# A change to a kernel

A Trainium2 kernel in raw Bass. Each change is traced through the code before it is run; then its result is given, and at the end why.

## The inputs

From the reference program:

~~~python
D_MODEL = 1024
BATCH = 1
SEQ = 512
DEPTH = 1
DEC_BATCH = 8
DEC_SEQ = 1
PAST_LEN = 512
PAGE_SIZE = 128
D_MIX = D_MODEL
H_A = 6
DK_A = 64
DV_A = 64
CHUNK_A = 64
H_B = 6
DK_B = 32
DV_B = 64
H_C = 4
DH_C = 64
DILATED_PAIRS = ((128, 1), (512, 4), (2048, 16))
QB_C = 128
QB_B = 128
N_GROUPS = 4
EXPERTS_PER_GROUP = 4
N_EXPERTS = N_GROUPS * EXPERTS_PER_GROUP
TOP_K_IN_GROUP = 2
D_FF_E = 512
PLE_DIM = 256
RMS_EPS = 1e-6
MASK_VALUE = -1e30
COL_SIZES = (H_A * DK_A, H_A * DK_A, H_A * DV_A, H_A * DV_A,
             H_B * 2 * DK_B, H_B * 2 * DK_B, H_B * DV_B,
             H_C * DH_C, H_C * DH_C, H_C * DH_C,
             H_C * DH_C, H_C * DH_C, H_C * DH_C,
             H_C * DH_C, H_C * DH_C, H_C * DH_C)
N_IN = 2 * H_A * DK_A + 2 * H_A * DV_A + 2 * H_B * 2 * DK_B + H_B * DV_B + 3 * len(DILATED_PAIRS) * H_C * DH_C
kernel_name = 'hybrid_hgrn2_diffattn_dilated_hmoe_step'
~~~

The reference program's inputs, by name, type and shape:

~~~text
x_prompt: float32 [1, 512, 1024]
x_sample: float32 [8, 1, 1024]
state_hgrn: float32 [1, 8, 6, 64, 64]
cache_k_diff: float32 [1, 40, 128, 6, 2, 32]
cache_v_diff: float32 [1, 40, 128, 6, 64]
cache_win128: float32 [1, 8, 128, 2, 4, 64]
cache_win512: float32 [1, 8, 512, 2, 4, 64]
cache_win2048: float32 [1, 8, 512, 2, 4, 64]
page_table: int32 [8, 4]
p_prompt: float32 [1, 1, 512, 256]
p_sample: float32 [1, 8, 1, 256]
norm_mix: float32 [1, 1024]
w_in: float32 [1, 1024, 4992]
hgrn_lb_logits: float32 [1, 384]
hgrn_norm: float32 [1, 64]
diff_lambda: float32 [1, 4, 32]
diff_norm: float32 [1, 64]
w_out: float32 [1, 1024, 1024]
norm_ffn: float32 [1, 1024]
router_group_w: float32 [1, 1024, 4]
router_group_b: float32 [1, 4]
router_expert_w: float32 [1, 1024, 16]
router_expert_b: float32 [1, 16]
moe_w_gate: float32 [1, 16, 1024, 512]
moe_w_up: float32 [1, 16, 1024, 512]
moe_w_down: float32 [1, 16, 512, 1024]
norm_ple: float32 [1, 1024]
ple_w_gate: float32 [1, 1024, 1024]
ple_w_proj: float32 [1, 256, 1024]
norm_final: float32 [1024]
~~~

## The kernel

This version passes the check below. Parts that the changes do not touch are left out, as marked.

~~~python
import numpy as np
import concourse.bass as bass
from concourse import mybir
from contextlib import ExitStack
F32 = mybir.dt.float32
BF16 = mybir.dt.bfloat16
I32 = mybir.dt.int32
U8 = mybir.dt.uint8
ALU = mybir.AluOpType
ACT = mybir.ActivationFunctionType
AX = mybir.AxisListType
P = 128
D = 1024
DC = D // P
SEQ = 512
NT = SEQ // P
NS = 8
NTOK = SEQ + NS
N_IN = 4992
# ... lines 20 to 33 left out
NE = 16
# ... lines 35 to 38 left out
MAXT = 2 * NE + 1
JOBS = (3, 3, 3, 4, 3, 3, 3, 3, 3, 2, 2, 2, 2, 2, 2, 2)
# ... lines 41 to 43 left out
RANK_AT = (0, 1, 2, 9, 3, 10, 4, 11, 5, 12, 6, 13, 7, 14, 8, 15)
STEP_JOBS = [JOBS[r] for r in RANK_AT]
BASE = [32 * sum(JOBS[:r]) for r in range(NE + 1)]
# ... lines 47 to 89 left out
    last = {sl: max(u for u in range(len(units)) if units[u][1] == sl) for sl in range(NSLAB)}
# ... lines 91 to 99 left out
    last, summed = unit_marks(units)
# ... lines 101 to 236 left out
def hybrid_kernel(nc, a, o):
    ctx = ExitStack()
    with ctx:
# ... lines 240 to 246 left out
        EXPERT = sb("EXPERT", [P, 2 * CAPW])
# ... lines 248 to 264 left out
        S = EXPERT[:, at0:at0 + SLAB].rearrange("p (c n) -> p c n", c=3)
# ... lines 266 to 279 left out
        dF_ = sb("dF", [P, 6 * SEQ])
        dF = dF_[:].rearrange("p (a c t) -> p a c t", a=2, c=3)
# ... lines 282 to 285 left out
        PT = sb("PT", [P, 2, SEQ])
# ... lines 287 to 295 left out
        gruns = sb("gruns", [P, DC])
        npage = sb("npage", [1, NS * PAGES], I32)
# ... lines 298 to 300 left out
        ps = ctx.enter_context(nc.psum_tensor("ps", [P, 8, 512], F32))
# ... lines 302 to 339 left out
        prodC = [dF_[0:96, b * 256:(b + 1) * 256] for b in range(6)]
        prodC += [EXPERT[0:96, 5 * D + k * 256:5 * D + (k + 1) * 256] for k in range(2)]
        prodD = xT[:].rearrange("p c t -> p (c t)")[:, DC * NTOK - NS * SLAB:].rearrange("p (b n) -> p b n", b=NS)
        ds = EXPERT[:, 2 * DC * SLAB + 12 * SEQ:2 * DC * SLAB + 12 * SEQ + NT * SLAB]
        hms = ds[0:96, 0:12]
        mB = ds[0:96, 16:24]
        hsel = ds[0:32, 32:36]
        mC = ds[0:32, 40:48]
        LD = ds[0:96, 48:56]
        LC = ds[0:32, 64:88].rearrange("p (g b) -> p g b", g=NG)
        st96 = ds[0:96, 96:104]
        st32 = ds[0:32, 112:120]
        anew = ds[0:8, 128:152]
        snd = ds[0:8, 160:172]
        snc = ds[0:8, 176:188].rearrange("p (g h) -> p g h", g=NG)
        MD = ds[0:8, 192:288]
        MC = ds[0:8, 288:384].rearrange("p (g b h) -> p g b h", g=NG, b=NS)
        dcst = ds[0:8, 768:768 + SLAB]
        names = """act_seq dve_seq pool_seq cload nload consts rstd_ok xn_ok xt_pe xt_ok gain_pe gain_ok unit_pe unit_ok outs
# ... lines 359 to 364 left out
            c_ok rank_pe rank_ok list_pe list_ok idxld past tab_rdy xg_idx mx_pe mx_ok sil_ok h_ok ht_pe ht_ok
            yc_ok comb_ok hn_e hn_ok hnt_pe hnt_ok  pg_pe pg_sig po_ok n4_e y_ok pleload  iot pp_t pp_c pp_m pp_o pload
            """.split()
        S_ = {n: sem(n) for n in names}
# ... lines 369 to 373 left out
        xgload = [sem(f"xgload{k}") for k in range(2)]
# ... lines 375 to 389 left out
        dflat = dF_[:]
        wflat = wk[:].rearrange("p a n -> p (a n)")
        xg = [PT[:].rearrange("p a n -> p (a n)"), dflat[:, D:2 * D]]
        xgT = [t_.rearrange("p (c t) -> p c t", c=DC) for t_ in (wflat[:, 2 * D:3 * D], samp_[:, N_IN - D:N_IN])]
# ... lines 394 to 396 left out
        Ub = [wflat[:, k * D:(k + 1) * D] for k in range(3)]
        Urow = [Ub[0], Ub[1], samp_[:, N_IN - D:N_IN], Ub[2], dflat[:, 10 * P:10 * P + D]]
        RT = [aflat[:, k * D:(k + 1) * D].rearrange("p (c t) -> p c t", c=DC) for k in range(4)]
        u2d = dram("u2d", [NTOK, D])
        q_d = dram("q_d", [NS, NQ])
        v_d = dram("v_d", [NS, SLAB])
        Yd = dram("Yd", [BASE[NE] + NE * 64, D])
        off = [0]
        def take(*shape, dt=F32):
            k = int(np.prod(shape))
            v_ = samp_[:, off[0]:off[0] + k]
            off[0] += k
            if dt != F32:
                v_ = v_.bitcast(dt)
            if len(shape) == 2:
                v_ = v_.rearrange("p (a b) -> p a b", a=shape[0])
            return v_
        T5 = NT + 1
        SEQ_T = (0, 1, NT, 2, 3)
        L = take(T5, 20)
        iti = take(P, dt=I32)
        iotaf = take(P)
        erow, jrow, xrow = iotaf[:, 0:NE], iotaf[:, 0:4], iotaf[:, 0:NE + 1]
        tokf, valid = take(T5), take(T5)
        toki = take(T5, dt=I32)
# ... lines 422 to 427 stand in the diff
        krev, key, rnk, capn, over = (take(NE) for _ in range(5))
        beats = take(NE, NE)
        okm = take(T5, NE)
        G = take(T5 * 5, 16).rearrange("p s (e f) -> p s e f", e=4)
        rs, cs = take(T5 * 5, 4), take(T5 * 5, 4)
        eq = [take(T5 * 5, 4) for _ in range(2)]
        ogv = take(T5, 4)
        O12, t12 = take(2 * T5, NE), take(2 * T5, NE)
        C = take(T5 * NE // 2, dt=BF16).rearrange("p (i e) -> p i e", i=T5)
        gm, gs, gw, e2, w1, w2 = (take(T5) for _ in range(6))
        t4 = take(T5, 4)
        m12, ek, rk, xk, qk, tk, mk = (take(2 * T5) for _ in range(7))
        q8 = take(2 * T5, 8)
        n8 = take(NE, 8)
        nx, incl, exc = (take(NE) for _ in range(3))
        hot = take(T5 * MAXT, dt=BF16).rearrange("p (m j) -> p m j", m=2 * T5)
        Tsel = take(2 * T5 * MAXT, dt=BF16).rearrange("p (m a j) -> p m a j", m=2 * T5, a=2)
        xcmp = take(NE + 1, NE)
        tabf = take(MAXT)
        tabi = take(MAXT, dt=I32)
        npf = take(2)
        npi = take(2, dt=I32)
# ... lines 450 to 455 stand in the diff
        z0 = 2 * BLOCK
        plp_ = EXPERT[:, z0:z0 + PC * D].rearrange("p (c n) -> p c n", c=PC)
        z0 += PC * D
        prow = [EXPERT[:, z0 + k * PLE:z0 + (k + 1) * PLE] for k in range(T5)]
        z0 += T5 * PLE
        pTt = [EXPERT[:, z0 + k * PLE:z0 + (k + 1) * PLE].rearrange("p (c t) -> p c t", c=PC) for k in range(2)]
        assert z0 + 2 * PLE <= 3 * BLOCK
        q0 = 3 * BLOCK
        nfin = EXPERT[:, q0:q0 + D]
        q0 += D
        hnT = [EXPERT[:, q0 + k * D:q0 + (k + 1) * D].rearrange("p (c t) -> p c t", c=DC) for k in range(2)]
        q0 += 2 * D
        sig = [EXPERT[:, q0 + k * D:q0 + (k + 1) * D] for k in range(2)]
        q0 += 2 * D
        pproj = [EXPERT[:, q0 + k * D:q0 + (k + 1) * D] for k in range(T5)]
        assert q0 + T5 * D <= 6 * BLOCK
        xflat = xT[:].rearrange("p c t -> p (c t)")
        assert off[0] <= N_IN - D
        PTf = PT[:].rearrange("p a n -> p (a n)")
        ybuf = [[aflat[:, k * D:(k + 1) * D] for k in range(2)], [aflat[:, (2 + k) * D:(3 + k) * D] for k in range(2)]]
        UNITS = projection_units()
        NU = len(UNITS)
        LASTU, SUMU = unit_marks(UNITS)
        STEPS = schedule(UNITS)
        QSL = SLAB // 4
# ... lines 481 to 504 left out
        assert all(j == 2 for j in STEP_JOBS[3::2])
        def phases(upto):
            return sum(1 + (j > 2) for j in STEP_JOBS[:upto])
        def phases_in(b, upto):
            return sum(1 + (STEP_JOBS[t] > 2) for t in range(b, upto, 2))
        PHASES = [(t, half) for t in range(STATIC) for half in range(1 + (STEP_JOBS[t] > 2))]
# ... lines 511 to 517 left out
        def width(p):
            step, half = PHASES[p]
            return 256 if half and STEP_JOBS[step] == 3 else 512
        PH1 = phases_in(1, STATIC)
        def stores(step):
            return {2: 2, 3: 6, 4: 4}[STEP_JOBS[step]]
# ... lines 524 to 527 left out
        def f2(ap, n):
            return ap.unsqueeze(2).to_broadcast([ap.shape[0], ap.shape[1], n])
        def f3(ap, n):
            return ap.unsqueeze(3).to_broadcast([ap.shape[0], ap.shape[1], ap.shape[2], n])
# ... lines 532 to 534 left out
        def _(sp):
# ... lines 536 to 584 left out
            def cached(b, kv):
# ... lines 586 to 595 left out
                for j in range(PAGES):
                    page = sp.value_load(npage[0:1, b * PAGES + j:b * PAGES + j + 1], min_val=0, max_val=NPOOL - 1)
                    sp.dma_start(kpage[buf][:, j, :].unsqueeze(1),
                                 pool_[bass.ds(page, 1)].rearrange("o t n -> t o n")).then_inc(ld, 16)
# ... lines 600 to 641 left out
            def load(step, kind, e):
                sp.dma_start(SLOT[slot(step, kind)].rearrange("p (e s n) -> p e s n", e=1, s=(1, 1, 2)[kind]),
                             wsrc[kind][:, e:e + 1] if isinstance(e, int) else wsrc[kind][:, bass.ds(e, 1)]
# ... lines 645 to 655 left out
            for p, i in enumerate(SEQ_T):
                sp.wait_ge(S_["u_ok"], p + 1)
                sp.dma_start(u2d[i * P:i * P + tile_rows(i), :], Urow[p][0:tile_rows(i), :]).then_inc(S_["u_st"], 16)
# ... lines 659 to 674 left out
            with sp.Fori(0, nloop) as i:
                e = sp.value_load(tabi[0:1, bass.ds(i + STATIC, 1)], min_val=0, max_val=NE - 1)
# ... lines 677 to 699 left out
        def _(pool):
            n = [0]
            def seq(ins):
                n[0] += 1
                ins.then_inc(S_["pool_seq"], 1)
                pool.wait_ge(S_["pool_seq"], n[0])
# ... lines 706 to 714 left out
            dist = iT[:, 0, 0:P].bitcast(I32)
            rowi = iT[:, 0, P:2 * P].bitcast(I32)
            coli = iT[:, 0, 2 * P:3 * P].bitcast(I32)
# ... lines 718 to 728 left out
            pool.wait_ge(S_["consts"], 5)
            pool.wait_ge(S_["tab_ok"], 1)
            own = mres[:].rearrange("p (a n) -> p a n", a=2)
            g.affine_select(out=own, in_=own, compare_op=ALU.is_ge, fill=NEG, base=0,
                            pattern=[[0, 2], [-1, P]], channel_multiplier=1).then_inc(S_["consts"], 1)
            pool.dma_start(Yd[BASE[NE]:].rearrange("(j p) n -> p j n", p=P),
                           PT[:].rearrange("p a n -> p (a n)").unsqueeze(1).to_broadcast([P, NE // 2, D])
                           ).then_inc(S_["idxld"], 16)
            for b in range(NS):
                kp, kd, q = kpage[b % 2], kdil[b % 2], qrep[b % 2]
                pool.wait_ge(kvload[b % 2], 16 * (KPER + 1) * (b // 2 + 1))
                g.tensor_tensor(kp, kp, q[:, 0:SLAB].unsqueeze(1).to_broadcast([P, PAGES, SLAB]), ALU.mult)
                g.tensor_tensor(kd[:, 0:2], kd[:, 0:2], q[:, SLAB:SLAB + 512].rearrange("p (g n) -> p g n", g=2), ALU.mult)
                g.tensor_tensor(kd[0:32, 2], kd[0:32, 2], q[0:32, SLAB + 512:NQ], ALU.mult).then_inc(S_["bq_ok"], 1)
            pool.wait_ge(S_["bq_ok"], NS)
            g.memset(ADz, 0.0)
            g.memset(ACz, 0.0).then_inc(S_["bq_ok"], 1)
            pool.wait_ge(S_["dec_done"], 1)
            seq(g.iota(toki, pattern=[[P, T5]], base=0, channel_multiplier=1))
            seq(g.memset(tri, 1.0))
            seq(g.memset(onesb, 1.0))
            seq(g.affine_select(out=tri, in_=tri, compare_op=ALU.is_ge, fill=0.0, base=-1,
                                pattern=[[1, P]], channel_multiplier=-1))
            seq(g.iota(iti, pattern=[[1, P]], base=0, channel_multiplier=0))
            g.memset(L, 0.0).then_inc(S_["iot"], 1)
# ... lines 754 to 775 stand in the diff
            pool.sem_inc(S_["past"], 1)
            for i in range(T5):
                r = tile_rows(i)
                if i >= 2:
                    pool.wait_ge(S_["comb_ok"], i - 1)
                for k in range(2):
                    g.indirect_dma_start(out=ybuf[i % 2][k][0:r, :], out_offset=None, in_=Yd,
                                         in_offset=bass.IndirectOffsetOnAxis(ap=seli[0:r, k * T5 + i:k * T5 + i + 1], axis=0)
                                         ).then_inc(yload[i % 2], 16)
        @block.scalar
        def _(act):
            n = [0]
            s = nc.scalar
            def seq(ins):
                n[0] += 1
                ins.then_inc(S_["act_seq"], 1)
                act.wait_ge(S_["act_seq"], n[0])
            act.dma_start(work2[0:24, 0:P], a["norms"]).then_inc(S_["nload"], 16)
            act.dma_start(work2[24:27, 0:P],
                          a["hgrn_lb_logits"].rearrange("l (c p) -> (l c) p", p=P)).then_inc(S_["nload"], 16)
            s.preload_act_table_set("natural_log_exp_and_others")
            act.wait_ge(S_["row_in"], 1)
            for i in range(NT + 1):
                r = tile_rows(i)
                act.wait_ge(xload[i], 16)
                seq(s.activation(work[0:r, 0:D], XM[0:r, i, :], ACT.Square, accum_out=ssq[0:r, i:i + 1]))
                seq(s.activation(ssq[0:r, i:i + 1], ssq[0:r, i:i + 1], ACT.Ln, bias=epsc[0:r, :], scale=1.0 / D))
                s.activation(rstd[0:r, i:i + 1], ssq[0:r, i:i + 1], ACT.Exp, scale=-0.5).then_inc(S_["rstd_ok"], 1)
            act.dma_start(gruns[:], a["norms"][8:16].rearrange("a (b c) -> (a b) c", c=DC)).then_inc(S_["cload"], 16)
# ... lines 805 to 1049 left out
            def store(p):
                step, half = PHASES[p]
                b, jobs, r = step % 2, STEP_JOBS[step], RANK_AT[step]
# ... lines 1053 to 1072 left out
            with act.Fori(0, nloop) as i:
# ... lines 1074 to 1078 left out
                for hf in range(2):
                    act.dma_start(yrow[bass.ds(i + STATIC, 1)][:, :, hf * 512:(hf + 1) * 512].rearrange("o p n -> p o n"),
                                  yb_[1][64 * hf:64 * hf + 64, 0:512].unsqueeze(1)).then_inc(ystore[1], 16)
# ... lines 1082 to 1119 left out
        def _(dve):
            n = [0]
            v = nc.vector
            def seq(ins):
                n[0] += 1
                ins.then_inc(S_["dve_seq"], 1)
                dve.wait_ge(S_["dve_seq"], n[0])
            v.memset(epsc, EPS).then_inc(S_["row_in"], 1)
            for i in range(NT + 1):
# ... lines 1129 to 1137 left out
                for h in range(2):
                    v.tensor_tensor(xT[:, 4 * h:4 * h + 4, i * P:i * P + r],
                                    ps[:, 2 * (i % 2) + h, :].rearrange("p (c t) -> p c t", c=4)[:, :, 0:r],
                                    f2(gains[:, 4 * h:4 * h + 4], r), ALU.mult).then_inc(S_["xt_ok"], 1)
# ... lines 1142 to 1149 left out
            seq(v.tensor_tensor(rw[:], rw[:], f2(gains[:, 8:16], 20), ALU.mult))
# ... lines 1151 to 1168 left out
            dist = iT[:, 0, 0:P].bitcast(I32)
            rowi = iT[:, 0, P:2 * P].bitcast(I32)
            coli = iT[:, 0, 2 * P:3 * P].bitcast(I32)
            md = iT[:, 1, 0:P].bitcast(I32)
            xr = iT[:, 1, P:2 * P].bitcast(I32)
# ... lines 1174 to 1187 left out
            def act_fn():
# ... lines 1189 to 1191 left out
                v.tensor_tensor(kF, kF, f2(omlb, NTOK), ALU.mult).then_inc(S_["prep_ok"], 1)
# ... lines 1193 to 1211 left out
            def gate_mul():
                dve.wait_ge(S_["row_exp"], 4)
                gt = gT.rearrange("p i n -> p (i n)").rearrange("p (h v) -> p h v", v=64)
                seq(v.tensor_tensor(gt, gt, hg[:].unsqueeze(1).to_broadcast([P, 30, 64]), ALU.mult))
            def lev_d(j):
# ... lines 1217 to 1221 left out
                if N == 1:
                    v.tensor_tensor(out[:, :, 0], b4[:, :, 0], f2(b4[:, :, 0, B - 1], 2 * B),
# ... lines 1224 to 1244 left out
            def lev_cp(i, l):
# ... lines 1246 to 1249 left out
                for e in range(2):
                    att = work2[:, e * SLAB:(e + 1) * SLAB].rearrange("p (c t) -> p c t", c=3)
                    src = ps[:, 2 + 2 * (k % 2) + e, 0:SLAB].rearrange("p (c t) -> p c t", c=3)
                    if l == 0:
                        last = v.tensor_tensor(att, src, ident[:].unsqueeze(1).to_broadcast([P, 3, P]), ALU.mult)
                    else:
                        last = v.copy_predicated(att, lmask[:, l - 1].unsqueeze(1).to_broadcast([P, 3, P]), src)
                last.then_inc(S_["lev_cp"], 1)
                dve.wait_ge(S_["lev_cp"], k + 1)
            def io_a(i):
# ... lines 1260 to 1262 left out
                v.tensor_tensor(work2[:, 1152:1536].rearrange("p (c t) -> p c t", c=3), b,
                                f2(b[:, :, P - 1], P), ALU.subtract).then_inc(S_["io_d"], 1)
# ... lines 1265 to 1271 left out
            def h_state(i):
                dve.wait_ge(S_["h_st_pe"], i + 1)
                src = ps[:, 7, 0:SLAB].rearrange("p (c n) -> p c n", c=3)
                bm = blk[:].unsqueeze(1).to_broadcast([P, 3, P])
                if i:
                    dve.wait_ge(S_["h_out_pe"], i + 1)
                    seq(v.tensor_tensor(Sadd, src, bm, ALU.mult))
                    seq(v.tensor_tensor(S, S, f2(ebl, P), ALU.mult))
# ... lines 1280 to 1313 left out
            def c_pv(n):
# ... lines 1315 to 1332 left out
                seq(v.tensor_tensor(both, both, tot.unsqueeze(1).to_broadcast([P, 2, HC]), ALU.mult))
                out = XM[:, x, 2 * SLAB:D]
                seq(v.tensor_tensor(out.rearrange("p (h d) -> p h d", h=HC), out.rearrange("p (h d) -> p h d", h=HC),
                                    f2(g_[:, HC:2 * HC], 64), ALU.mult))
# ... lines 1337 to 1344 left out
            def dec_new():
# ... lines 1346 to 1359 left out
                seq(v.tensor_tensor(MD.rearrange("p (b r) -> p b r", b=NS), snd.unsqueeze(1).to_broadcast([NS, NS, 12]),
                                    f2(ident[0:NS, 0:NS], 12), ALU.mult))
                for g in range(NG):
                    last = v.tensor_tensor(MC[:, g], snc[:, g].unsqueeze(1).to_broadcast([NS, NS, HC]),
                                           f2(ident[0:NS, 0:NS], HC), ALU.mult)
# ... lines 1365 to 1403 left out
            def dec_v(u):
                b, win = divmod(u, 2)
                dve.wait_ge(S_["pv_pe"], u + 1)
                if win:
                    v.tensor_tensor(prodC[b].rearrange("p (h d) -> p h d", h=HC),
                                    ps[0:96, 1, 0:256].rearrange("p (h d) -> p h d", h=HC),
                                    f2(sel4[0:96, 0:HC], 64), ALU.mult).then_inc(S_["pv_ok"], 1)
                else:
                    v.tensor_tensor(prodD[:, b].rearrange("p (h d) -> p h d", h=HB),
                                    ps[:, 0, 0:SLAB].rearrange("p (h d) -> p h d", h=HB),
                                    f2(sel4[:, 0:HB], 64), ALU.mult).then_inc(S_["pv_ok"], 1)
            def dst_new():
# ... lines 1416 to 1418 left out
                seq(v.tensor_tensor(stK, stK, kF[:, :, SEQ:NTOK].rearrange("p c b -> p b c").unsqueeze(3).to_broadcast(
# ... lines 1420 to 1422 left out
                for c in range(3):
                    seq(v.tensor_tensor(stS[:, :, c], stS[:, :, c], f2(fex[:, c], 64), ALU.mult))
                seq(v.tensor_tensor(Qz, id8.rearrange("p (b e) -> p b e", b=NS).unsqueeze(1).to_broadcast([P, 3, NS, NS]),
                                    qF[:, :, SEQ:NTOK].unsqueeze(3).to_broadcast([P, 3, NS, NS]), ALU.mult))
# ... lines 1427 to 1433 left out
            def dec_out():
                dve.wait_ge(S_["ot_pe"], 2)
                md = dcst[:, 0:SLAB].rearrange("p (h d) -> p h d", h=HB)
                seq(v.tensor_tensor(md, samp[:, 6 * SLAB:7 * SLAB].rearrange("p (h d) -> p h d", h=HB),
                                    f2(anew[:, 0:6], 64), ALU.mult))
# ... lines 1439 to 1441 left out
                for g in range(NG):
                    seq(v.tensor_tensor(dcst[:, 0:256].rearrange("p (h d) -> p h d", h=HC),
                                        samp3[:, g, 2].rearrange("p (h d) -> p h d", h=HC),
                                        f2(anew[:, 8 + 4 * g:12 + 4 * g], 64), ALU.mult))
# ... lines 1446 to 1450 left out
            def ro(i):
# ... lines 1452 to 1460 left out
                X3 = X.rearrange("p (h v) -> p h v", h=12)
                seq(v.tensor_tensor(sq, X, X, ALU.mult))
                v.tensor_reduce(q, sq.rearrange("p (h v) -> p h v", h=12), AX.X, ALU.add).then_inc(S_["ro_sq"], 1)
                dve.wait_ge(S_["ro_e"], i + 1)
                seq(v.tensor_tensor(X3, X3, f2(q, 64), ALU.mult))
                v.tensor_tensor(X[:, 0:SLAB], X[:, 0:SLAB], gT[:, i], ALU.mult)
                v.tensor_tensor(X3[:, 6:12], X3[:, 6:12], dg[:].unsqueeze(1).to_broadcast([P, 6, 64]),
                                ALU.mult).then_inc(S_["ro_ok"], 1)
            def finish(i):
                r = tile_rows(i)
                b = i % 2
                dve.wait_ge(S_["pg_sig"], i + 1)
                if i == 0:
                    dve.wait_ge(S_["pp_o"], T5)
                seq(v.tensor_tensor(sig[b][0:r], sig[b][0:r], pproj[i][0:r], ALU.mult))
                v.tensor_tensor(XM[0:r, i, :], XM[0:r, i, :], sig[b][0:r], ALU.add).then_inc(S_["po_ok"], 1)
            def last_norm(i):
                r = tile_rows(i)
                dve.wait_ge(S_["n4_e"], i + 1)
                dve.wait_ge(S_["pleload"], 32)
                v.scalar_tensor_tensor(out=XM[0:r, i, :], in0=XM[0:r, i, :], scalar=rstd[0:r, i:i + 1],
                                       in1=nfin[0:r, :], op0=ALU.mult, op1=ALU.mult).then_inc(S_["y_ok"], 1)
            does = dict(act_fn=act_fn, log_f=log_f, gate_fn=gate_fn, lev_d=lev_d, lev_q=lev_q, lev_cp=lev_cp, io_a=io_a, io_b=io_b, h_state=h_state,
                        d_s=d_s, d_t=d_t, c_s=c_s, c_pv=c_pv, dec_new=dec_new, dec_q=dec_q, dec_soft=dec_soft, dec_norm=dec_norm, gate_mul=gate_mul,
                        dec_wt=dec_wt, dec_v=dec_v, dst_new=dst_new, dst_o=dst_o, dec_out=dec_out, ro=ro)
# ... lines 1486 to 1491 stand in the diff
            seq(v.tensor_scalar(valid, tokf, float(NTOK), None, ALU.is_lt))
            seq(v.tensor_tensor(tokf, tokf, valid, ALU.mult))
            seq(v.tensor_copy(iti[:, 0:T5], tokf))
            seq(v.tensor_scalar(iti[:, T5:2 * T5], iti[:, 0:T5], P - 1, None, ALU.bitwise_and))
            seq(v.tensor_tensor(iti[:, 0:T5], iti[:, 0:T5], iti[:, T5:2 * T5], ALU.subtract))
            for k in range(2):
                v.tensor_copy(parts[:, k * T5:(k + 1) * T5, 0], iti[:, T5:2 * T5])
                seq(v.tensor_copy(parts[:, k * T5:(k + 1) * T5, 1], iti[:, 0:T5]))
# ... lines 1500 to 1505 stand in the diff
            def residual(p, h):
                i = SEQ_T[p]
                r = tile_rows(i)
                bk = 2 + 2 * (p % 2)
                dve.wait_ge(xload[i], 32)
                dve.wait_ge(S_["wo_pe"], WO_AT[i, h or 0])
                if h is None:
                    for q in range(4):
                        own = slice(q * 256, (q + 1) * 256)
                        last = v.tensor_tensor(XM[0:NS, i, own], XM[0:NS, i, own], ps[32 * q:32 * q + NS, bk, 0:256], ALU.add)
                    last.then_inc(S_["hres_ok"], 1)
                    return
                both = slice(h * 512, (h + 1) * 512)
                src = ps[0:r, bk + h, :]
                ins = v.tensor_tensor(XM[0:r, i, both], XM[0:r, i, both], src, ALU.add)
                if h != 0:
                    ins.then_inc(S_["hres_ok"], 1)
            def half_columns(p):
                r = tile_rows(SEQ_T[p])
                dve.wait_ge(S_["ut_pe"], p + 1)
                if p >= 4:
                    dve.wait_ge(S_["rl_pe"], p - 3)
                v.tensor_copy(RT[p % 4][:, 0:4, 0:r],
                              ps[:, 6, :].rearrange("p (c t) -> p c t", c=4)[:, :, 0:r]).then_inc(S_["ut_ok"], 1)
            def unit_rows(p):
# ... lines 1531 to 1573 left out
            S25 = T5 * 5
            seq(v.tensor_tensor(G, Lv.unsqueeze(2).to_broadcast([P, S25, 4, 4]),
                                Lv.unsqueeze(3).to_broadcast([P, S25, 4, 4]), ALU.is_ge))
            seq(v.tensor_tensor(G, G, before.unsqueeze(1).to_broadcast([P, S25, 4, 4]), ALU.mult))
            v.tensor_reduce(rs, G, AX.X, ALU.add)
            seq(v.tensor_reduce(cs, G.rearrange("p s e f -> p s f e"), AX.X, ALU.add))
            seq(v.tensor_tensor(rs, rs, cs, ALU.subtract))
            for k in range(2):
                last = v.tensor_tensor(eq[k], rs, place[k].unsqueeze(1).to_broadcast([P, S25, 4]), ALU.is_equal)
            seq(last)
            eqv = [e_.rearrange("p (i s) e -> p i s e", i=T5) for e_ in eq]
            seq(v.tensor_tensor(ogv, eqv[0][:, :, 0], f2(valid, 4), ALU.mult))
            for k in range(2):
                last = v.tensor_tensor(O12[:, k * T5:(k + 1) * T5].rearrange("p i (g e) -> p i g e", g=NGRP), eqv[k][:, :, 1:5],
                                       ogv.unsqueeze(3).to_broadcast([P, T5, 4, 4]), ALU.mult)
            seq(last)
            v.tensor_tensor(C, O12[:, 0:T5], O12[:, T5:2 * T5], ALU.add).then_inc(S_["c_ok"], 1)
            gl = L[:, :, 0:4]
            k5 = [P, 2, T5, NE]
            twice = t12.rearrange("p (k i) e -> p k i e", k=2)
            O4 = O12.rearrange("p (k i) e -> p k i e", k=2)
            def pick(out, values):
                seq(v.tensor_tensor(twice, O4, values, ALU.mult))
                seq(v.tensor_reduce(out, t12, AX.X, ALU.add))
            seq(v.tensor_reduce(gm, gl, AX.X, ALU.max))
            v.tensor_tensor(t4, gl, f2(gm, 4), ALU.subtract).then_inc(S_["rt_e"], 1)
# ... lines 1600 to 1607 stand in the diff
            seq(v.tensor_scalar(over, rnk, 8.5, None, ALU.is_lt))
            seq(v.scalar_tensor_tensor(out=capn, in0=rnk, scalar=float(FIXED), in1=over, op0=ALU.is_equal, op1=ALU.add))
# ... lines 1610 to 1615 stand in the diff
            seq(v.tensor_tensor(exc, incl, nx, ALU.subtract))
            seq(v.scalar_tensor_tensor(out=exc, in0=exc, scalar=float(NE - 1), in1=rnk, op0=ALU.add, op1=ALU.subtract))
            pick(rk, okm.unsqueeze(1).to_broadcast(k5))
            seq(v.tensor_tensor(q8, f2(rk, 8), kcon.unsqueeze(1).to_broadcast([P, 2 * T5, 8]), ALU.is_ge))
            seq(v.tensor_reduce(qk, q8, AX.X, ALU.add))
            pick(ek, rnk.unsqueeze(1).unsqueeze(1).to_broadcast(k5))
            v.tensor_scalar(mk, ek, float(FIXED), 32.0, ALU.is_equal, ALU.mult)
            pick(xk, exc.unsqueeze(1).unsqueeze(1).to_broadcast(k5))
            seq(v.tensor_scalar(mk, mk, 96.0, None, ALU.add))
            seq(v.scalar_tensor_tensor(out=rk, in0=qk, scalar=-64.0, in1=rk, op0=ALU.mult, op1=ALU.add))
            seq(v.scalar_tensor_tensor(out=mk, in0=rk, scalar=0.0, in1=mk, op0=ALU.is_lt, op1=ALU.mult))
            seq(v.tensor_tensor(rk, rk, mk, ALU.add))
            seq(v.tensor_scalar(mk, qk, 1.0, None, ALU.min))
            seq(v.tensor_tensor(xk, xk, qk, ALU.add))
            seq(v.tensor_tensor(xk, xk, mk, ALU.mult))
            seq(v.tensor_tensor(tk, xk, ek, ALU.add))
            v.tensor_tensor(Rsel, iotaf.unsqueeze(1).to_broadcast([P, 2 * T5, P]), f2(rk, P), ALU.is_equal)
# ... lines 1633 to 1638 stand in the diff
            seq(v.tensor_tensor(beats, rnk.unsqueeze(1).to_broadcast([P, NE, NE]), f2(erow, NE), ALU.is_equal))
            seq(v.tensor_tensor(beats, beats, erow.unsqueeze(1).to_broadcast([P, NE, NE]), ALU.mult))
# ... lines 1641 to 1648 stand in the diff
            seq(v.tensor_tensor(tk, tk, mk, ALU.min))
            seq(v.tensor_tensor(tk, tk, rk, ALU.add))
            seq(v.tensor_copy(seli, tk))
            v.tensor_copy(npi, npf).then_inc(S_["tab_rdy"], 1)
            dve.wait_ge(S_["gexp"], 2)
            seq(v.tensor_reduce(gs, t4, AX.X, ALU.add))
            seq(v.reciprocal(gw, gs))
            seq(v.tensor_scalar(gs, e2, 1.0, None, ALU.add))
            seq(v.reciprocal(w1, gs))
            seq(v.tensor_tensor(w1, w1, gw, ALU.mult))
# ... lines 1659 to 1668 stand in the diff
                v.tensor_tensor(h, h, ps[64:P, 2 + p % 2, 0:width(p)], ALU.mult).then_inc(S_["h_ok"], 1)
            def result(p):
                step, half = PHASES[p]
                b = step % 2
                dve.wait_ge(dn_pe[b], done(p))
                if p == 0:
                    dve.wait_ge(S_["u_st"], 16 * T5)
# ... lines 1676 to 1682 stand in the diff
                    nxt = PHASES[p][0] + 1
                    front(nxt + 1, nxt % 2, 32 * STEP_JOBS[nxt])
                if p:
                    result(p - 1)
            result(PH - 1)
            with dve.Fori(0, nloop) as i:
                dve.wait_ge(S_["sil_ok"], i + PH + 1)
                v.tensor_tensor(hid[0], hid[0], ps[64:P, 2, :], ALU.mult).then_inc(S_["h_ok"], 1)
                front(i + NE + 1, 1, 64)
                dve.wait_ge(dn_pe[1], i + PH1 + 1)
                dve.wait_ge(ystore[1], i * 32 + STORED[1])
                v.tensor_copy(yb_[1][:, 0:512], ps[:, 5, :]).then_inc(S_["yc_ok"], 1)
            def combine(i):
                r = tile_rows(i)
                dve.wait_ge(yload[i % 2], 32 * (i // 2 + 1))
                seq(v.scalar_tensor_tensor(out=XM[0:r, i, :], in0=ybuf[i % 2][0][0:r, :], scalar=w1[0:r, i:i + 1],
                                           in1=XM[0:r, i, :], op0=ALU.mult, op1=ALU.add))
                v.scalar_tensor_tensor(out=XM[0:r, i, :], in0=ybuf[i % 2][1][0:r, :], scalar=w2[0:r, i:i + 1],
                                       in1=XM[0:r, i, :], op0=ALU.mult, op1=ALU.add).then_inc(S_["comb_ok"], 1)
                dve.wait_ge(S_["hn_e"], i + 1)
                if i == 0:
                    dve.wait_ge(ystore[0], STORED[0])
                    dve.wait_ge(ystore[1], nloop * 32 + STORED[1])
                if i >= 3:
                    dve.wait_ge(S_["hnt_pe"], i - 2)
                v.tensor_scalar(Ub[i % 3][0:r, :], XM[0:r, i, :], rstd[0:r, i:i + 1], None,
                                ALU.mult).then_inc(S_["hn_ok"], 1)
            def gate_columns(i):
# ... lines 1711 to 1716 left out
                v.tensor_tensor(hnT[i % 2][:, :, 0:r], ps[:, 0:2, :].rearrange("p b (c t) -> p (b c) t", c=4)[:, :, 0:r],
                                f2(gains[:, 16:24], r), ALU.mult).then_inc(S_["hnt_ok"], 1)
# ... lines 1719 to 1731 left out
        def _(pe):
# ... lines 1733 to 1774 left out
            def lev_mm(i, l):
# ... lines 1776 to 1786 left out
                for c in range(3):
                    for e in range(2):
                        h = slice(64 * e, 64 * e + 64)
# ... lines 1790 to 1819 left out
            def d_s(n):
# ... lines 1821 to 1829 left out
                for m in range(2):
                    r = slice(64 * e + 32 * m, 64 * e + 32 * m + 32)
# ... lines 1832 to 1859 left out
            def c_s(n):
# ... lines 1861 to 1867 left out
                own = slice(x * P, (x + 1) * P)
                for g in ((1, 2) if kind == "res" else (0,)):
                    for e in range(2):
                        r = slice(64 * e, 64 * e + 64)
# ... lines 1872 to 1952 left out
            def dst_o():
# ... lines 1954 to 1956 left out
                for c in range(3):
                    for b in range(NS):
                        for e in range(2):
                            h = slice(64 * e, 64 * e + 64)
# ... lines 1961 to 2072 left out
            logits(2)
            wout(4, 0)
            columns_of(3)
            wout(4, 1)
            logits(3)
            wout(4, 2)
            columns_of(4)
            logits(4)
            def pcolumns(i):
                r = tile_rows(i)
                if i == 0:
                    pe.wait_ge(S_["pload"], 16 * (T5 + 1))
                if i >= 2:
                    pe.wait_ge(S_["pp_c"], i - 1)
                for c in range(PC):
                    last = t.transpose(ps[:, 2 + i % 2, c * P:c * P + r], prow[i][0:r, c * P:(c + 1) * P], ident[0:r, 0:r])
                last.then_inc(S_["pp_t"], 1)
            def pproducts(i):
                r = tile_rows(i)
                pe.wait_ge(S_["pp_c"], i + 1)
                if i >= 2:
                    pe.wait_ge(S_["pp_o"], i - 1)
                for hf in range(2):
                    for c in range(PC):
                        last = t.matmul(ps[0:r, 4 + 2 * (i % 2) + hf, :], pTt[i % 2][:, c, 0:r],
                                        plp_[:, c, hf * 512:(hf + 1) * 512], start=(c == 0), stop=(c == PC - 1))
# ... lines 2099 to 2115 stand in the diff
                    pe.wait_ge(xgload[b], n_ld)
                for c in range(DC):
                    last = t.transpose(ps[:, c // 4, (c % 4) * P:(c % 4) * P + r], xg[b][0:r].rearrange("t (p c) -> t c p", c=DC)[:, c],
                                       ident[0:r, 0:r])
                last.then_inc(S_["mx_pe"], 1)
            def gate_up(step, half, bank, c0, c1):
                x = xgT[step % 2]
                for c in range(c0, c1):
                    for q in range(4):
                        w = weight(step, q // 2)[:, c, :]
                        if half and STEP_JOBS[step] == 3:
                            last = t.matmul(ps[32 * q:32 * q + 32, bank, 0:256], x[:, c, 64:96],
                                            w[:, 256 * (q % 2):256 * (q % 2) + 256], start=(c == 0), stop=(c == DC - 1))
                        else:
                            at = 64 * half + 32 * (q % 2)
                            last = t.matmul(ps[32 * q:32 * q + 32, bank, :], x[:, c, at:at + 32], w,
                                            start=(c == 0), stop=(c == DC - 1))
                if c1 == DC:
                    last.then_inc(gu_pe[step % 2], 1)
            def gate_up_start(p):
                step, half = PHASES[p]
                if half == 0:
                    pe.wait_ge(S_["mx_ok"], step + 1)
                    for kind in range(2):
                        pe.wait_ge(wload[slot(step, kind)], 16 * uses(step, kind))
                gate_up(step, half, 2 + p % 2, 0, DC // 2)
# ... lines 2142 to 2146 left out
                for f in range(n):
                    last = t.transpose(ps[:, HT_BANK[k], 64 * f:64 * f + 64], h[:, f // 2, f % 2], ident[0:64, 0:64])
                last.then_inc(S_["ht_pe"], 1)
            def hidden(p):
                pe.wait_ge(S_["h_ok"], p + 1)
                columns_of_h(p % 2, width(p) // P)
            def down(step, half, k, f0, f1):
                for f in range(f0, f1):
                    for q in range(4):
                        w = weight(step, 2)[:, f]
                        if half and STEP_JOBS[step] == 3:
                            at = 64 * (f % 2) + 32 * (f // 2)
                            last = t.matmul(ps[32 * q:32 * q + 32, 5 + k, 0:256], hidT[k][:, at:at + 32],
                                            w[:, 256 * q:256 * q + 256], start=(f == 0), stop=(f == FC - 1))
                        else:
                            at, hf = 64 * f + 32 * (q % 2), q // 2
                            last = t.matmul(ps[32 * q:32 * q + 32, 5 + k, :], hidT[k][:, at:at + 32],
                                            w[:, hf * 512:(hf + 1) * 512], start=(f == 0), stop=(f == FC - 1))
                if f1 == FC:
                    last.then_inc(dn_pe[step % 2], 1)
            def down_start(p, f1):
                step, half = PHASES[p]
                pe.wait_ge(S_["ht_ok"], p + 1)
                if half == 0:
                    pe.wait_ge(wload[slot(step, 2)], 16 * uses(step, 2))
# ... lines 2172 to 2179 stand in the diff
                    hidden(p - 1)
                gate_up_rest(p)
                if ends_step(p):
                    nxt = PHASES[p][0] + 1
                    rows(nxt % 2, 32 * STEP_JOBS[nxt], 16 * (nxt // 2 + 1))
                if p:
                    down_start(p - 1, FC if p < PH - 1 else FC // 2)
            hidden(PH - 1)
            step, half = PHASES[PH - 2]
            down(step, half, 0, FC // 2, FC)
            down_start(PH - 1, FC)
            pe.wait_ge(S_["tab_rdy"], 1)
            nloop = pe.value_load(npi[0:1, 0:1], min_val=1, max_val=NE + 1)
            with pe.Fori(0, nloop) as i:
                pe.wait_ge(S_["mx_ok"], i + NE)
                for kind in range(2):
                    pe.wait_ge(wload[slot(STATIC, kind)], i * 16 + 16 * uses(STATIC, kind))
                gate_up(STATIC, 0, 2, 0, DC)
                pe.wait_ge(xgload[1], i * 16 + 16 * (LOOP_AT + 2))
                pe.sem_inc(S_["past"], 1)
                rows(1, 64, None)
                pe.wait_ge(S_["h_ok"], i + PH + 1)
                pe.sem_inc(S_["past"], 1)
                columns_of_h(0, FC)
                pe.wait_ge(S_["yc_ok"], i + PH)
                pe.wait_ge(S_["ht_ok"], i + PH + 1)
# ... lines 2206 to 2273 left out
~~~

## The check

Each version is built for the chip and then run in the instruction-level simulator with its race detector on. The run must end, and the outputs must be finite and agree with the reference within bounds. A version can fail by a data race, a semaphore race, a deadlock, NaN or inf, wrong values, a read of memory that it has not written, or a refusal by the build. The simulator fills memory that was never written with NaN and refuses most reads of bytes that still belong to an earlier tile.

## Change 1, to the kernel above

~~~diff
--- before.py
+++ after.py
@@ -422,6 +422,10 @@
         tri = take(P // 2, dt=BF16)
         onesb = take(P // 2, dt=BF16)
         parts = take(2 * T5, 2)
+        partsb = take(T5, dt=BF16).rearrange("p (i a) -> p i a", i=T5)
+        early = take(P)
+        pos0 = take(T5)
+        idx0 = take(1, dt=I32)
         before = take(4, 4)
         place = [take(4) for _ in range(2)]
         kcon = take(8)
@@ -450,6 +454,7 @@
         seli = take(2 * T5, dt=I32)
         idxall = take(MAXT, dt=I32)
         idxc = [take(1, dt=I32) for _ in range(2)]
+        R0 = dF_[:, T5 * P:T5 * P + T5 * P // 2].bitcast(BF16).rearrange("p (m n) -> p m n", m=T5)
         Rsel = dF_[:, 0:T5 * P].bitcast(BF16).rearrange("p (m n) -> p m n", m=2 * T5)
         assert off[0] <= N_IN, off[0]
         ple_ = EXPERT[:, 0:DC * D].rearrange("p (c n) -> p c n", c=DC)
@@ -754,22 +759,25 @@
             pool.wait_ge(S_["idxld"], 16)
             pool.wait_ge(S_["list_ok"], 1)
             pool.wait_ge(S_["u_st"], 16 * T5)
+            g.indirect_dma_start(out=xg[0][0:32 * STEP_JOBS[0]], out_offset=None, in_=u2d,
+                                 in_offset=bass.IndirectOffsetOnAxis(ap=idx0[0:32 * STEP_JOBS[0]], axis=0)).then_inc(xgload[0], 16)
+            pool.wait_ge(S_["list_ok"], 2)
             def gather(j, b, r, count):
                 g.tensor_copy(idxc[b], idxall[:, j]).then_inc(S_["xg_idx"], 1)
                 pool.wait_ge(S_["xg_idx"], count)
                 pool.sem_inc(S_["past"], 1)
                 g.indirect_dma_start(out=xg[b][0:r], out_offset=None, in_=u2d,
                                      in_offset=bass.IndirectOffsetOnAxis(ap=idxc[b][0:r], axis=0)).then_inc(xgload[b], 16)
-            for step in range(NE):
+            for step in range(1, NE):
                 if step >= 2:
                     pool.wait_ge(S_["mx_pe"], step - 1)
                 r = RANK_AT[step]
-                gather(slice(r, r + 1), step % 2, 32 * JOBS[r], step + 1)
+                gather(slice(r, r + 1), step % 2, 32 * JOBS[r], step)
             pool.wait_ge(S_["tab_rdy"], 1)
             nloop = pool.value_load(npi[0:1, 0:1], min_val=1, max_val=NE + 1)
             with pool.Fori(0, nloop) as i:
                 pool.wait_ge(S_["mx_pe"], i + NE)
-                gather(bass.ds(i + NE, 1), 1, 64, i + NE + 1)
+                gather(bass.ds(i + NE, 1), 1, 64, i + NE)
             pool.wait_ge(ystore[0], STORED[0])
             pool.wait_ge(ystore[1], nloop * 32 + STORED[1])
             pool.wait_ge(S_["mx_ok"], nloop + NE)
@@ -1486,6 +1494,10 @@
             for step, *arg in STEPS:
                 if step in does:
                     does[step](*arg)
+            def front(n, b, r):
+                dve.wait_ge(S_["mx_pe"], n)
+                v.tensor_tensor(xgT[b][:, :, 0:r], ps[:, 0:2, :].rearrange("p b (c t) -> p (b c) t", c=4)[:, :, 0:r],
+                                f2(gruns[:], r), ALU.mult).then_inc(S_["mx_ok"], 1)
             dve.wait_ge(S_["iot"], 1)
             seq(v.tensor_copy(iotaf, iti))
             seq(v.tensor_copy(tokf, toki))
@@ -1500,6 +1512,9 @@
             seq(v.tensor_tensor(before, jrow.unsqueeze(1).to_broadcast([P, 4, 4]), f2(jrow, 4), ALU.is_lt))
             seq(v.tensor_scalar(place[0], jrow, -3.0, None, ALU.add))
             seq(v.tensor_scalar(place[1], jrow, -2.0, None, ALU.add))
+            v.tensor_copy(partsb, parts[:, 0:T5])
+            seq(v.tensor_scalar(early, iotaf, 32.0 - 1024.0, None, ALU.add))
+            seq(v.tensor_scalar(early[:, 64:96], iotaf[:, 64:96], -64.0 - 1024.0, None, ALU.add))
             seq(v.tensor_scalar(kcon, iotaf[:, 1:9], 64.0, None, ALU.mult))
             seq(v.tensor_scalar(krev, erow, -1e6, FIXED * 1e6, ALU.mult, ALU.add))
             seq(v.scalar_tensor_tensor(out=krev, in0=krev, scalar=0.0, in1=erow, op0=ALU.max, op1=ALU.subtract))
@@ -1600,8 +1615,10 @@
             pick(m12, L[:, :, 4:20].unsqueeze(1).to_broadcast(k5))
             v.tensor_tensor(e2, m12[:, T5:2 * T5], m12[:, 0:T5], ALU.subtract).then_inc(S_["rt_e"], 1)
             dve.wait_ge(S_["rank_pe"], 1)
-            cnt = ps[:, 1, 80:96]
-            ranks = ps[:, 1, 0:80].rearrange("p (i e) -> p i e", i=T5)
+            cnt = ps[:, 6, 80:96]
+            ranks = ps[:, 6, 0:80].rearrange("p (i e) -> p i e", i=T5)
+            seq(v.scalar_tensor_tensor(out=pos0, in0=C[:, :, 0], scalar=-1024.0, in1=ranks[:, :, 0], op0=ALU.mult, op1=ALU.add))
+            v.tensor_tensor(R0, early.unsqueeze(1).to_broadcast([P, T5, P]), f2(pos0, P), ALU.is_equal).then_inc(S_["rank_ok"], 1)
             seq(v.scalar_tensor_tensor(out=key, in0=cnt, scalar=float(NE), in1=krev, op0=ALU.mult, op1=ALU.add))
             seq(v.tensor_tensor(beats, key.unsqueeze(1).to_broadcast([P, NE, NE]), f2(key, NE), ALU.is_gt))
             seq(v.tensor_reduce(rnk, beats, AX.X, ALU.add))
@@ -1610,6 +1627,8 @@
             v.scalar_tensor_tensor(out=okm, in0=capn.unsqueeze(1).to_broadcast([P, T5, NE]), scalar=-32.0, in1=ranks,
                                    op0=ALU.mult, op1=ALU.add)
             seq(v.scalar_tensor_tensor(out=over, in0=capn, scalar=-32.0, in1=cnt, op0=ALU.mult, op1=ALU.add))
+            dve.wait_ge(S_["list_pe"], 1)
+            v.tensor_copy(idx0, ps[:, 2, 0:1]).then_inc(S_["list_ok"], 1)
             seq(v.tensor_tensor(n8, f2(over, 8), kcon.unsqueeze(1).to_broadcast([P, NE, 8]), ALU.is_gt))
             seq(v.tensor_reduce(nx, n8, AX.X, ALU.add))
             seq(v.tensor_tensor_scan(incl, ones[:, 0:NE], nx, 0.0, ALU.mult, ALU.add))
@@ -1633,6 +1652,9 @@
             seq(v.tensor_tensor(hot, iotaf[:, 0:MAXT].unsqueeze(1).to_broadcast([P, 2 * T5, MAXT]), f2(tk, MAXT), ALU.is_equal))
             v.tensor_tensor(Tsel, hot.unsqueeze(2).to_broadcast([P, 2 * T5, 2, MAXT]), f3(parts, MAXT),
                             ALU.mult).then_inc(S_["rank_ok"], 1)
+            front(1, 0, 32 * STEP_JOBS[0])
+            dve.wait_ge(S_["list_pe"], 2)
+            v.tensor_copy(idxall, ps[:, 6, 96:96 + MAXT]).then_inc(S_["list_ok"], 1)
             seq(v.tensor_tensor(xcmp, incl.unsqueeze(1).to_broadcast([P, NE + 1, NE]), f2(xrow, NE), ALU.is_le))
             seq(v.tensor_reduce(tabf[:, NE:MAXT], xcmp, AX.X, ALU.add))
             seq(v.tensor_scalar(tabf[:, NE:MAXT], tabf[:, NE:MAXT], float(NE - 1), None, ALU.min))
@@ -1641,8 +1663,6 @@
             seq(v.tensor_reduce(tabf[:, 0:NE], beats, AX.X, ALU.add))
             seq(v.tensor_copy(tabi, tabf))
             seq(v.tensor_scalar(npf, incl[:, NE - 1:NE].to_broadcast([P, 2]), 1.0, None, ALU.add))
-            dve.wait_ge(S_["list_pe"], 1)
-            v.tensor_copy(idxall, ps[:, 1, 96:96 + MAXT]).then_inc(S_["list_ok"], 1)
             seq(v.tensor_scalar(mk, tk, FIXED + 0.5, 32.0, ALU.is_gt, ALU.mult))
             seq(v.scalar_tensor_tensor(out=mk, in0=tk, scalar=96.0, in1=mk, op0=ALU.mult, op1=ALU.add))
             seq(v.tensor_scalar(tk, tk, 64.0, float(BASE[NE] - 64 * NE), ALU.mult, ALU.add))
@@ -1659,10 +1679,6 @@
             seq(v.tensor_tensor(w2, w1, e2, ALU.mult))
             dve.wait_ge(S_["tab_rdy"], 1)
             nloop = dve.value_load(npi[0:1, 0:1], min_val=1, max_val=NE + 1)
-            def front(n, b, r):
-                dve.wait_ge(S_["mx_pe"], n)
-                v.tensor_tensor(xgT[b][:, :, 0:r], ps[:, 0:2, :].rearrange("p b (c t) -> p (b c) t", c=4)[:, :, 0:r],
-                                f2(gruns[:], r), ALU.mult).then_inc(S_["mx_ok"], 1)
             def gated(p):
                 dve.wait_ge(S_["sil_ok"], p + 1)
                 h = hid[p % 2][:, 0:width(p)]
@@ -1676,7 +1692,6 @@
                 if half == 0 and step >= 2:
                     dve.wait_ge(ystore[b], stored_before(step))
                 v.tensor_copy(yb_[b][:, 512 * half:512 * half + width(p)], ps[:, 5 + p % 2, 0:width(p)]).then_inc(S_["yc_ok"], 1)
-            front(1, 0, 32 * STEP_JOBS[0])
             for p in range(PH):
                 gated(p)
                 if ends_step(p):
@@ -2099,17 +2114,16 @@
                 last.then_inc(S_["pp_m"], 1)
             pe.wait_ge(S_["c_ok"], T5 + 1)
             Cf = C.rearrange("p i e -> p (i e)")
-            t.matmul(ps[:, 1, 0:T5 * NE], tri, Cf, start=True, stop=False)
+            t.matmul(ps[:, 6, 0:T5 * NE], tri, Cf, start=True, stop=False)
             for k in range(1, T5):
-                t.matmul(ps[:, 1, k * NE:T5 * NE], onesb, Cf[:, 0:(T5 - k) * NE], start=False, stop=(k == T5 - 1))
+                t.matmul(ps[:, 6, k * NE:T5 * NE], onesb, Cf[:, 0:(T5 - k) * NE], start=False, stop=(k == T5 - 1))
             for k in range(T5):
-                last = t.matmul(ps[:, 1, T5 * NE:(T5 + 1) * NE], onesb, C[:, k], start=(k == 0), stop=(k == T5 - 1))
+                last = t.matmul(ps[:, 6, T5 * NE:(T5 + 1) * NE], onesb, C[:, k], start=(k == 0), stop=(k == T5 - 1))
             last.then_inc(S_["rank_pe"], 1)
             pe.wait_ge(S_["rank_ok"], 1)
-            for m in range(2 * T5):
+            for i in range(T5):
                 for k in range(2):
-                    last = t.matmul(ps[:, 1, 96:96 + MAXT], Rsel[:, m], Tsel[:, m, k], start=(m + k == 0),
-                                    stop=(m + k == 2 * T5))
+                    last = t.matmul(ps[:, 2, 0:1], R0[:, i], partsb[:, i, k:k + 1], start=(i + k == 0), stop=(i + k == T5))
             last.then_inc(S_["list_pe"], 1)
             def rows(b, r, n_ld):
                 if n_ld is not None:
@@ -2172,8 +2186,13 @@
                 if p >= 2:
                     pe.wait_ge(S_["yc_ok"], p - 1)
                 down(step, half, p % 2, 0, f1)
-            pe.wait_ge(S_["list_ok"], 1)
             rows(0, 32 * STEP_JOBS[0], 16)
+            pe.wait_ge(S_["rank_ok"], 2)
+            for m in range(2 * T5):
+                for k in range(2):
+                    last = t.matmul(ps[:, 6, 96:96 + MAXT], Rsel[:, m], Tsel[:, m, k], start=(m + k == 0),
+                                    stop=(m + k == 2 * T5))
+            last.then_inc(S_["list_pe"], 1)
             for p in range(PH):
                 gate_up_start(p)
                 if p:
~~~

### Trace

1. Hunks in order.
- New samp_ views `partsb`, `early`, `pos0`, `idx0`: 5+128+5+1 = 139 words.
- `R0` = `dF_` columns 640 to 960, as bf16 [P,5,128].
- Pool: a first gather with `idx0` into `xg[0]` after `list_ok` 1, then a wait for 2; the loop starts at step 1 and the `xg_idx` counts drop by one.
- DVE: `front` is defined earlier; constants `partsb` and `early` are added.
- `cnt`/`ranks` move from bank 1 to bank 6; `pos0` and `R0` are built, `rank_ok` 1.
- `idx0` is copied from bank 2 after `list_pe` 1.
- After `Tsel`: `front(1, ...)`, then `idxall` from bank 6 after `list_pe` 2. The old copy and old `front` call go.
- PE: ranks in bank 6; a short list matmul in bank 2; `rows(0)` without the `list_ok` wait; then the full list in bank 6.

2. Space. The takes sum in words as follows. L to toki: 371. tri, onesb, parts: 148, giving 519. The new 139 gives 658. before, place, kcon: 32, giving 690. Five NE vectors, beats, okm: 416, giving 1106. G, rs, cs, eq: 800, giving 1906. ogv, O12, t12, C: 380, giving 2286. gm to w2, t4, the seven 2*T5: 120, giving 2406. q8, n8, nx/incl/exc: 256, giving 2662. hot, Tsel: 495, giving 3157. xcmp, tabf, tabi, npf, npi: 342, giving 3499. seli, idxall, idxc: 45, giving 3544. `assert off[0] <= N_IN - D` allows 3968, and `xgT[1]` starts at 3968.

3. Shapes. `take(T5, dt=BF16)` is 5 words, hence 10 bf16, rearranged to [P,5,2]; `parts[:, 0:T5]` is [P,5,2]. `R0` is 320 words = 640 bf16 = 5x128. Its neighbours are `Rsel` 0 to 640, `xg[1]` 1024 to 2048 and `Urow[4]` 1280 to 2304: no overlap. What lines 394 to 396 place is not shown.

4. Does the early list name the same slots as the full one? FIXED is left out, but `JOBS[3]` = 4 and `capn` adds one at rnk == FIXED, which fits 3. `krev` gives expert 0 the largest bonus, so it has rank 0, and `RANK_AT[0]` = 0. For it capn = 1, so rk = rank-32. Rank 0 gives -32, plus 96 = slot 64; rank 31 gives slot 95; rank 32 gives slot 0; rank 95 gives 63; rank 96 gives rk 64, so qk = 1 and it goes to another job. In the early list `early[n]` = n+32-1024 outside 64..95 and n-64-1024 inside. Slot 0 matches rank 32, slot 63 rank 95, slot 64 rank 0, slot 95 rank 31. Slots 96 on match rank 128 on, but only 0:96 are read, as `STEP_JOBS[0]` is 3. The two agree.

5. False matches? A token outside expert 0 has pos0 = its prefix count, at least 0, while `early` is at most 127+32-1024 = -865. Invalid rows have `ogv` zero, so C is zero. An empty slot sums to 0, a valid row of u2d. Values stay below 2^24 in fp32. `partsb` holds 0..127 and multiples of 128 up to 512, exact in bf16.

6. Matmul flags. In bank 2, `start=(i + k == 0)` fires once and `stop` at i=4, k=1, since 5 = T5. The operands are `R0[:, i]` [128,128] bf16 and a [128,1] bf16 column; the output is one fp32 column. The `pos0` instruction has one PSUM input, which the Trainium skill permits (two would read zeros). `idx0` is written as int32 from PSUM into SBUF, a legal conversion like that of `idxall`.

7. Is bank 6 free for the ranks? `half_columns` reads it on DVE, before C is produced, and PE waits `c_ok` T5+1, whose last increment is C's. A possible earlier tenant is `pproducts`, which uses banks 4 to 7 with its own evacuation count. But line 2099 is the end of that function and line 2100 is the `c_ok` wait, so no call stands between; the calls are in left-out code after. Bank 2's printed earlier reader is `residual(4, ...)`, on DVE and before C. Unseen users of these banks cannot be excluded, but the printed ones close.

8. Bank 6, second list. Its `start=True` clears bits over the bank, not data, and the bank must not be read by DVE meanwhile. PE waits `rank_ok` 2, incremented by `Tsel`, after the reads by `pos0`, `key`, `okm` and `over`; each is followed by a `seq` wait on DVE. `idxall` waits `list_pe` 2. The later bank 6 writer is `down` for p=1, behind `h_ok` 2, which DVE gives after that copy.

9. Bank 2 afterwards. `gate_up_start(0)` writes it. The `idx0` read increments `list_ok`; Pool waits 1, gathers, `xgload[0]` reaches 16, `rows(0, ..., 16)` waits it. That chain orders the read before the write. The removed `list_ok` wait on PE guarded bank 1, now free of lists; `rows` writes banks 0 and 1, whose earlier printed users precede.

10. Deadlock? PE ranks -> DVE `R0` (`rank_ok` 1) -> PE short list (`list_pe` 1) -> DVE `idx0` (`list_ok` 1) -> Pool gather -> PE `rows`. DVE meanwhile runs to `Tsel` (`rank_ok` 2), then waits in `front` for `mx_pe` 1, which `rows` gives. PE then meets `rank_ok` 2, gives `list_pe` 2, DVE gives `list_ok` 2, and Pool goes on. No cycle. `gate_up_start(0)` needs `mx_ok` 1, already issued by `front`.

11. Counts. `xg_idx`: step 1 waits 1, step 8 waits 8, step 15 waits 15; loop i=0 waits 16 = i+NE. `xgload[0]`: 16 from the new gather, 32 at step 2, matching `16 * (nxt // 2 + 1)`. `xgload[1]` is unchanged. `mx_pe` and `mx_ok` totals are unchanged. `rank_ok` and `list_ok` have DVE as sole printed incrementer, `list_pe` PE; each second increment follows the wait on the first.

12. Buffers of the earlier `front`. It writes `xgT[0]` = `wflat[2D:3D]`, which is `Urow[3]`. Its store is finished because Pool waited `u_st` 16*T5 before the gather that led to `mx_pe` 1. `xg[0]` is PT, the source of the Yd zero store; Pool waited `idxld` 16. `gruns` was loaded near the start; the DVE wait for it is in left-out lines, but none is among the removed ones. `Rsel` and `Tsel` stay unwritten until PE reads them, as `front(1)` touches neither.

13. New DVE neighbours. `partsb` is issued without its own wait, but two `seq` operations follow it on DVE's strict FIFO before PE can pass `rank_ok` 1. `early` is written whole, waited on, then overwritten in 64..95. `pos0` is waited on before `R0` reads it.

14. Forecast: a pass. The riskiest new access is the ranks in bank 6, closed by `pe.wait_ge(S_["c_ok"], T5 + 1)` and, for the second list, `pe.wait_ge(S_["rank_ok"], 2)`. The remaining doubt is unseen users of `dF_` columns 640 to 960 and of banks 2 and 6.

Verdict before the run: it passes the check (chance of passing: 84 in 100).

### Result

The version passed the check. It also gave the right result on a Trainium2 chip.

## Why change 1 passed

A near version failed with a data race:

~~~text
RaceCondition: Single-core race (core 0)
WRITE(dF) without proper synchronization with prior op READ(dF) that updates u_st to 80, but this WRITE only waited on u_st >= 0. The prior op is SDMA packets on HWDGE queue of SP (qSPDynamicHW) engines 0,1,2,3,4,5,6,7,8,9,10,11,12,13,14,15 (#219 on engine 0).
Prior Instruction I-1153 :  SP DMACopy wait:S[u_ok]>=5 out=[dt.float32@u2d_set+393216:[[1024, 128], [1, 1024]]] in=[dt.float32@dF_set+1280:[[3072, 128], [1, 1024]]] queue=qSPDynamicHW mode=Copy oob_is_err=True cce_op=AluOpType.bypass single_packet=False ant_dge_precooked=True  update:S[u_st]+=16
[cut]
~~~

From that version to this one:

~~~diff
--- before.py
+++ after.py
@@ -455,5 +455,5 @@
         idxall = take(MAXT, dt=I32)
         idxc = [take(1, dt=I32) for _ in range(2)]
-        R0 = dF_[:, 1280:1280 + T5 * P // 2].bitcast(BF16).rearrange("p (m n) -> p m n", m=T5)
+        R0 = dF_[:, T5 * P:T5 * P + T5 * P // 2].bitcast(BF16).rearrange("p (m n) -> p m n", m=T5)
         Rsel = dF_[:, 0:T5 * P].bitcast(BF16).rearrange("p (m n) -> p m n", m=2 * T5)
         assert off[0] <= N_IN, off[0]
@@ -1514,5 +1514,6 @@
             seq(v.tensor_scalar(place[1], jrow, -2.0, None, ALU.add))
             v.tensor_copy(partsb, parts[:, 0:T5])
-            seq(v.tensor_scalar(early, iotaf, -1024.0, None, ALU.add))
+            seq(v.tensor_scalar(early, iotaf, 32.0 - 1024.0, None, ALU.add))
+            seq(v.tensor_scalar(early[:, 64:96], iotaf[:, 64:96], -64.0 - 1024.0, None, ALU.add))
             seq(v.tensor_scalar(kcon, iotaf[:, 1:9], 64.0, None, ALU.mult))
             seq(v.tensor_scalar(krev, erow, -1e6, FIXED * 1e6, ALU.mult, ALU.add))
~~~

The easiest place to break was the memory given to `R0`. DVE writes it in `v.tensor_tensor(R0, ...)` while SP may still be storing the last unit rows. `Urow[4]` is `dflat[:, 10 * P:10 * P + D]`, columns 1280 to 2304 of dF. SP reads it with the fifth store into `u2d`, and DVE's printed `u_st` wait comes only later, in `result` for p = 0.

The passing version puts `R0` at `dF_[:, T5 * P:T5 * P + T5 * P // 2]`, columns 640 to 960: after `Rsel` (0 to 640), before `xg[1]` (1024) and `Urow[4]`. No wait is needed between the write of `R0` and SP's read of `Urow[4]`, as their bytes in dF do not overlap.

The near version began `R0` at 1280, inside `Urow[4]`. Its message names the read: I-1153, dF offset 1280, row 384 of `u2d`, after `u_ok` 5, raising `u_st` to 80 = 16 * 5. The write is cut from the message; of the lines that differ between the two versions only that of `R0` touches dF, so it is the `R0` comparison, which waited on `u_st` >= 0. The ordering rule comes from the message, the ranges from the code.

The near version's unshifted `early` also gave slot n rank n, while `rk`, from which the full list and `seli` are built, places rank 0 in slot 64. By the code this would misalign rows; its values were not run to a verdict. The passing `early` matches.

The trace in hindsight. The forecast was right. Step 3 decided it: it laid `R0` at 640 to 960 against `Rsel`, `xg[1]` and `Urow[4]`. Step 4 rightly closed the slot order, which the near version lacked. Step 10 is loose: "already issued by `front`" is not ordered. PE can reach that wait first; `front` needs only `mx_pe` 1, already given by `rows`, so the wait still ends. Step 8 calls `down` for p=1 the later bank 6 writer, but `HT_BANK` is left out; `h_ok` 1 also follows the copy, so the ordering holds either way. Steps 3, 7 and 9 leaned on left-out users of dF and of banks 0, 1, 2 and 6; the simulator run found no race there, and the chip run separately gave the right result.

To carry over. When a new scratch view is carved from a shared buffer, compare its column range with every view a queued DMA may still be reading, and where they overlap look for a wait on that DMA's semaphore before the write.
